# Second-norm reciprocal root: spread over partitions by a DRAM round trip instead of TensorE, with a later finish for the first up-projection

A Trainium2 kernel in raw Bass, reviewed for correctness before it was run.

## The reference

~~~python
import jax, jax.numpy as jnp
from jax import lax
import numpy as np
D_MODEL = 1024
BATCH = 1
SEQ = 1024
DEPTH = 1
DEC_BATCH = 8
DEC_SEQ = 1
PAST_LEN = 2048
PAGE_SIZE = 128
N_HEADS = 16
HEAD_DIM = 64
N_KV_HEADS = 4
GROUP = N_HEADS // N_KV_HEADS
ATTN_WIDTH = N_HEADS * HEAD_DIM
KV_WIDTH = N_KV_HEADS * HEAD_DIM
WINDOW = 128
ATTN_BLOCK = WINDOW
ATTN_SCALE = HEAD_DIM ** -0.5
NEG_BIG = -1e30
SGU_CHUNK = 128
SGU_WIDTH = D_MODEL
SGU_GROUPS = 8
SGU_GROUP_DIM = SGU_WIDTH // SGU_GROUPS
D_FF = 4 * D_MODEL
EPS = 1e-6
IN_SIZES = (SGU_WIDTH, SGU_WIDTH, ATTN_WIDTH, KV_WIDTH, KV_WIDTH, D_MODEL, D_MODEL)
IN_WIDTH = sum(IN_SIZES)
IN_OFFSETS = tuple(int(o) for o in np.cumsum(IN_SIZES)[:-1])
kernel_name = "hybrid_gated_sgu_swa_decoder_step"
def rmsnorm(x, g):
    xf = x.astype(jnp.float32)
    y = xf * lax.rsqrt(jnp.mean(xf * xf, axis=-1, keepdims=True) + EPS)
    return (y * g.astype(jnp.float32)).astype(x.dtype)
def alibi_slopes():
    h = jnp.arange(1, N_HEADS + 1, dtype=jnp.float32)
    return jnp.exp2(-8.0 * h / N_HEADS)
def in_proj(x, ln1_g, w_in):
    xn = rmsnorm(x, ln1_g)
    h = xn @ w_in
    u, v, q, k, va, ga, gb = jnp.split(h, IN_OFFSETS, axis=-1)
    u = jax.nn.gelu(u)
    v = jax.nn.gelu(v)
    lead = x.shape[:-1]
    q = q.reshape(lead + (N_KV_HEADS, GROUP, HEAD_DIM))
    k = k.reshape(lead + (N_KV_HEADS, HEAD_DIM))
    va = va.reshape(lead + (N_KV_HEADS, HEAD_DIM))
    return u, v, q, k, va, ga, gb
def sink_attend(q, k, v, dist, valid, sinks, slopes):
    s = jnp.einsum('...qhgd,...shd->...hgqs', q, k).astype(jnp.float32) * ATTN_SCALE
    s = s - slopes.reshape(N_KV_HEADS, GROUP, 1, 1) * dist.astype(jnp.float32)
    s = jnp.where(valid, s, NEG_BIG)
    sink = jnp.broadcast_to(sinks.astype(jnp.float32).reshape(N_KV_HEADS, GROUP, 1, 1), s.shape[:-1] + (1,))
    p = jax.nn.softmax(jnp.concatenate([s, sink], axis=-1), axis=-1)[..., :-1]
    return jnp.einsum('...hgqs,...shd->...qhgd', p.astype(v.dtype), v)
def swa_prompt(q, k, v, sinks, slopes):
    B, T = q.shape[0], q.shape[1]
    nb = T // ATTN_BLOCK
    qb = q.reshape(B, nb, ATTN_BLOCK, N_KV_HEADS, GROUP, HEAD_DIM)
    kb = k.reshape(B, nb, ATTN_BLOCK, N_KV_HEADS, HEAD_DIM)
    vb = v.reshape(B, nb, ATTN_BLOCK, N_KV_HEADS, HEAD_DIM)
    prev = lambda a: jnp.concatenate([jnp.zeros_like(a[:, :1]), a[:, :-1]], axis=1)
    kband = jnp.concatenate([prev(kb), kb], axis=2)
    vband = jnp.concatenate([prev(vb), vb], axis=2)
    qi = jnp.arange(ATTN_BLOCK)[:, None] + ATTN_BLOCK
    kj = jnp.arange(2 * ATTN_BLOCK)[None, :]
    diff = qi - kj
    blk = jnp.arange(nb)[:, None, None]
    key_ok = (blk * ATTN_BLOCK + kj[None] - ATTN_BLOCK) >= 0
    valid = (((diff >= 0) & (diff <= WINDOW))[None] & key_ok)[:, None, None]
    o = sink_attend(qb, kband, vband, diff, valid, sinks, slopes)
    w = min(WINDOW, T)
    return o.reshape(B, T, ATTN_WIDTH), k[:, T - w:], v[:, T - w:]
def swa_sample(q, k, v, cache_k, cache_v, sinks, slopes):
    T = q.shape[1]
    w_buf = cache_k.shape[1]
    kf = jnp.concatenate([cache_k, k], axis=1)
    vf = jnp.concatenate([cache_v, v], axis=1)
    diff = (jnp.arange(T)[:, None] + w_buf) - jnp.arange(w_buf + T)[None, :]
    valid = (diff >= 0) & (diff <= WINDOW)
    o = sink_attend(q, kf, vf, diff, valid, sinks, slopes)
    return o.reshape(q.shape[0], T, ATTN_WIDTH), kf[:, T:], vf[:, T:]
def causal_mix_matrix(sgu_w):
    mask = jnp.tril(jnp.ones((SGU_CHUNK, SGU_CHUNK), dtype=bool))
    return sgu_w * mask.astype(sgu_w.dtype)
def sgu_prompt(u, v, g, sgu_w, sgu_b):
    B, T, _ = v.shape
    nc = T // SGU_CHUNK
    vn = rmsnorm(v, g).reshape(B, nc, SGU_CHUNK, SGU_GROUPS, SGU_GROUP_DIM)
    mixed = jnp.einsum('gts,bcsgd->bctgd', causal_mix_matrix(sgu_w), vn) + sgu_b.T[None, None, :, :, None]
    return u * mixed.reshape(B, T, SGU_WIDTH)
def sgu_sample(u, v, g, sgu_w, sgu_b):
    Bd, T, _ = v.shape
    vn = rmsnorm(v, g)
    vg = vn.reshape(Bd, T, SGU_GROUPS, SGU_GROUP_DIM)
    w = causal_mix_matrix(sgu_w)[:, :T, :T]
    mixed = jnp.einsum('gts,bsgd->btgd', w, vg) + sgu_b[:, :T].T[None, :, :, None]
    return u * mixed.reshape(Bd, T, SGU_WIDTH), vn
def merge_and_ffn(x, a, b, ga, gb, w_oa, w_ob, w_out, ln2_g, w_up, w_down):
    h = jax.nn.sigmoid(ga) * (a @ w_oa) + jax.nn.sigmoid(gb) * (b @ w_ob)
    x = x + h @ w_out
    xn = rmsnorm(x, ln2_g)
    return x + jnp.square(jax.nn.relu(xn @ w_up)) @ w_down
def setup_inputs(seed: int = 0) -> dict:
    key = jax.random.key(seed)
    ks = jax.random.split(key, 20)
    nrm = lambda k, shape, scale: jax.random.normal(k, shape, jnp.float32) * scale
    gain = lambda k, shape: 1.0 + nrm(k, shape, 0.02)
    cache_shape = (DEPTH, DEC_BATCH, WINDOW, N_KV_HEADS, HEAD_DIM)
    return {
        "x_prompt": nrm(ks[0], (BATCH, SEQ, D_MODEL), 1.0),
        "x_sample": nrm(ks[1], (DEC_BATCH, DEC_SEQ, D_MODEL), 1.0),
        "cache_k_win": nrm(ks[2], cache_shape, 1.0),
        "cache_v_win": nrm(ks[3], cache_shape, 1.0),
        "ln1_g": gain(ks[4], (DEPTH, D_MODEL)),
        "w_in": nrm(ks[5], (DEPTH, D_MODEL, IN_WIDTH), D_MODEL ** -0.5),
        "sgu_norm_g": gain(ks[6], (DEPTH, SGU_WIDTH)),
        "sgu_w": nrm(ks[7], (DEPTH, SGU_GROUPS, SGU_CHUNK, SGU_CHUNK), 0.5 * SGU_CHUNK ** -0.5),
        "sgu_b": 1.0 + nrm(ks[8], (DEPTH, SGU_GROUPS, SGU_CHUNK), 0.1),
        "attn_sinks": nrm(ks[9], (DEPTH, N_HEADS), 1.0),
        "w_oa": nrm(ks[10], (DEPTH, SGU_WIDTH, D_MODEL), SGU_WIDTH ** -0.5),
        "w_ob": nrm(ks[11], (DEPTH, ATTN_WIDTH, D_MODEL), ATTN_WIDTH ** -0.5),
        "w_out": nrm(ks[12], (DEPTH, D_MODEL, D_MODEL), D_MODEL ** -0.5),
        "ln2_g": gain(ks[13], (DEPTH, D_MODEL)),
        "w_up": nrm(ks[14], (DEPTH, D_MODEL, D_FF), D_MODEL ** -0.5),
        "w_down": nrm(ks[15], (DEPTH, D_FF, D_MODEL), D_FF ** -0.5),
        "lnf_g": gain(ks[16], (D_MODEL,)),
    }
def reference(x_prompt, x_sample, cache_k_win, cache_v_win, ln1_g, w_in, sgu_norm_g, sgu_w, sgu_b,
              attn_sinks, w_oa, w_ob, w_out, ln2_g, w_up, w_down, lnf_g):
    slopes = alibi_slopes().astype(jnp.float32)
    xp, xs = x_prompt, x_sample
    kp_l, vp_l, ks_l, vs_l, sv_l = [], [], [], [], []
    for l in range(DEPTH):
        u, v, q, k, va, ga, gb = in_proj(xp, ln1_g[l], w_in[l])
        a = sgu_prompt(u, v, sgu_norm_g[l], sgu_w[l], sgu_b[l])
        b, kw, vw = swa_prompt(q, k, va, attn_sinks[l], slopes)
        xp = merge_and_ffn(xp, a, b, ga, gb, w_oa[l], w_ob[l], w_out[l], ln2_g[l], w_up[l], w_down[l])
        kp_l.append(kw)
        vp_l.append(vw)
        u, v, q, k, va, ga, gb = in_proj(xs, ln1_g[l], w_in[l])
        a, vrows = sgu_sample(u, v, sgu_norm_g[l], sgu_w[l], sgu_b[l])
        b, kw, vw = swa_sample(q, k, va, cache_k_win[l], cache_v_win[l], attn_sinks[l], slopes)
        xs = merge_and_ffn(xs, a, b, ga, gb, w_oa[l], w_ob[l], w_out[l], ln2_g[l], w_up[l], w_down[l])
        ks_l.append(kw)
        vs_l.append(vw)
        sv_l.append(vrows)
    y_prompt = rmsnorm(xp, lnf_g)
    y_sample = rmsnorm(xs, lnf_g)
    new_k_win_prompt = jnp.stack(kp_l)
    new_v_win_prompt = jnp.stack(vp_l)
    new_k_win_sample = jnp.stack(ks_l)
    new_v_win_sample = jnp.stack(vs_l)
    new_sgu_v_sample = jnp.stack(sv_l)
    return (y_prompt, y_sample, new_k_win_prompt, new_v_win_prompt, new_k_win_sample, new_v_win_sample, new_sgu_v_sample)
_drawn_inputs = setup_inputs
def setup_inputs(seed=0):
    import zlib
    import numpy as np
    out = dict(_drawn_inputs(seed))
    spreads = {}
    factors = {'ln1_g': 2.717, 'sgu_norm_g': 19.523, 'ln2_g': 3.099, 'lnf_g': 23.461, 'attn_sinks': 5.943}
    for name, (base, spread) in spreads.items():
        noise = np.random.default_rng([zlib.crc32(name.encode()), seed]).standard_normal(out[name].shape)
        drawn = base * np.exp(spread * noise) if base else spread * noise
        out[name] = __import__('jax').numpy.asarray(drawn.astype(out[name].dtype))
    for name, factor in factors.items():
        out[name] = (out[name] * factor).astype(out[name].dtype)
    return out
~~~

## The kernel before

This version passed the check below.

Parts that the change does not touch are left out, as marked.

~~~python
from contextlib import ExitStack
import concourse.bass as bass
from concourse import mybir
from concourse.alu_op_type import AluOpType as ALU
F32 = mybir.dt.float32
F32R = mybir.dt.float32r
ACT = mybir.ActivationFunctionType
ds = bass.ds
class Chain:
    def __init__(self, eng, sem):
        self.eng, self.sem, self.n, self.local, self.outer = eng, sem, 0, 0, []
    def link(self, instruction):
        instruction.then_inc(self.sem, 1)
        self.local += 1
        self.eng.wait_ge(self.sem, self.n + self.local)
    def enter(self, i, per):
        self.outer.append((self.n + self.local, per))
        self.n, self.local = self.n + self.local + i * per, 0
    def leave(self, turns):
        before, per = self.outer.pop()
        assert self.local == per, self.local
        self.n, self.local = before + turns * per, 0
def build_trunk(nc, x_prompt, x_sample, cache_k, cache_v, ln1_g, w_in, sgu_norm_g, sgu_w, sgu_b,
                sinks, w_oa, w_ob, w_out, ln2_g, w_up, w_down, lnf_g,
                y_prompt, y_sample, k_win_p, v_win_p, k_win_s, v_win_s, sgu_v_s, x_keep, xn_keep, h_keep):
    P = 128
    SEQ, D = x_prompt.shape[1], x_prompt.shape[2]
    NB = x_sample.shape[0]
    T = SEQ + NB
    NT = 3
    TN = T // NT
    KT = D // P
    NBLK = SEQ // P
    NTOK = NBLK + 1
    W, NG, HD = cache_k.shape[2], cache_k.shape[3], cache_k.shape[4]
    H = sinks.shape[1]
    HPG = H // NG
    GS = sgu_w.shape[1]
    NC = w_up.shape[2] // D
    EPS = 1e-6
    SCALE = float(HD) ** -0.5
    ROWS = [P] * NBLK + [NB]
    assert T == NT * TN and TN <= 512 and W == P and HD == 64 and HPG == 4 and GS == KT and NB * H == P
    OU, OV, OQ = 0, D, 2 * D
    OK = OQ + H * HD
    OVA = OK + NG * HD
    OGA = OVA + NG * HD
    OGB = OGA + D
    w_in, w_oa, w_ob, w_out = w_in[0], w_oa[0], w_ob[0], w_out[0]
    w_up, w_down = w_up[0], w_down[0]
    RB = [(6, NBLK, NTOK), (7, 0, 4), (6, 4, NBLK)]
    JA = 0
    JB = JA + 3 * NG
    JW = JB + KT
    NS = (JB + 3) * NT
    NU = NG * NBLK
    assert NBLK == 8 and KT == 8 and NT == 3 and NG % 2 == 0
    with ExitStack() as ctx:
        at = [(nc.sbuf_base + 31) // 32 * 32]
        def region(nbytes):
            start = at[0]
            at[0] += (nbytes + 31) // 32 * 32
            assert at[0] <= nc.sbuf_usable_end, at[0]
            return start
        def place(name, shape, dt, offset):
            return nc.alloc_sbuf_tensor_at(name, shape, dt, offset=offset)
        def sb(name, shape, dt=F32):
            n = 4
            for s in shape[1:]:
                n *= s
            return place(name, shape, dt, region(n))
        ACTB = KT * T * 4
# ... lines 73 to 85 left out
        q_st, k_hi, k_lo, v_dup = [], [], [], []
        for par, r_ in enumerate((r_2, r_3)):
            q_st.append(place(f"q_st{par}", [P, HPG, T], F32R, r_))
            k_hi.append(place(f"k_hi{par}", [P, T], F32R, r_ + 4 * HPG * T))
# ... lines 90 to 95 left out
        YS = 4
# ... lines 97 to 101 left out
        CB = NB * NG * HD * 4
# ... lines 103 to 119 left out
        HT = T // 2
        HN = HT // 2
        MH = KT // 2
        MW = MH * P
# ... lines 124 to 150 left out
        SW = 2 * P + 1
# ... lines 152 to 163 left out
        XS, XB = 5, 4 * KT * P
# ... lines 165 to 167 left out
        ps = ctx.enter_context(nc.psum_tensor("ps", [P, 8, 512], F32))
        def pset(s, rows=slice(0, P)):
            return ps[rows, 3 * s:3 * s + 3, 0:TN]
        KA = KT // 2
# ... lines 172 to 175 left out
        def turned(t):
            first = 2 + 2 * (t % 2)
            return ps[:, first:first + 2, :].rearrange("p a (k q) -> p (a k) q", q=P)
        def by3(ap):
            return ap.rearrange("p (b t) -> p b t", b=NT)
        def toks(t):
            return slice(t * P, t * P + ROWS[t])
        def sem(name):
            return ctx.enter_context(nc.semaphore(name))
# ... lines 185 to 201 left out
        o_moved = sem("o_moved")
        cache_in, dk_turned, dk_moved, dst_ready = sem("cache_in"), sem("dk_turned"), sem("dk_moved"), sem("dst_ready")
        dst_done = sem("dst_done")
        dst_moved, dprod_ready, ds_ready, dmasked, dexp = sem("dst_moved"), sem("dprod_ready"), sem("ds_ready"), sem("dmasked"), sem("dexp")
        dprobs, dp_turned, dp_moved, dpv_done, do_ready, db_ready = (sem(n) for n in ("dprobs", "dp_turned", "dp_moved", "dpv_done", "do_ready", "db_ready"))
        dbias_ready = sem("dbias_ready")
        nsink_ready = sem("nsink_ready")
        sgu_in, sgu_masked, wt_turned, wt_ready = sem("sgu_in"), sem("sgu_masked"), sem("wt_turned"), sem("wt_ready")
        gain_in = sem("gain_in")
        gate_ready, vt_turned, v_sq, v_rstd, vn_ready, mixed, mix_ready = (sem(n) for n in ("gate_ready", "vt_turned", "v_sq", "v_rstd", "vn_ready", "mixed", "mix_ready"))
        vs_stored = sem("vs_stored")
        xn_kept = [sem(f"xn_kept{n}") for n in range(XS)]
        kv_in, kv_done = sem("kv_in"), sem("kv_done")
        xn_in = {(kh, th): sem(f"xn_in{kh}{th}") for kh in range(2) for th in range(2)}
        h_added = [sem(f"h_added{m}") for m in range(8)]
        h_kept = [sem(f"h_kept{n}") for n in range(4)]
        res_in = {(kh, th): sem(f"res_in{kh}{th}") for kh in range(2) for th in range(2)}
        sq_ready, sq_added = sem("sq_ready"), sem("sq_added")
        ss_ready, var_ready, rs_ready, rb_ready, rb_moved = (sem(n) for n in ("ss_ready", "var_ready", "rs_ready", "rb_ready", "rb_moved"))
        wb_in = [sem(f"wb_in{n}") for n in range(5)]
        t_added = sem("t_added")
        s1_in, s2_in, s3_in, s4_in = sem("s1_in"), sem("s2_in"), sem("s3_in"), sem("s4_in")
        wp_hi_ready, wp_split = sem("wp_hi_ready"), sem("wp_split")
        xp_hi_ready, xp_split = sem("xp_hi_ready"), sem("xp_split")
        prod_done, out_a, out_v = sem("prod_done"), sem("out_a"), sem("out_v")
        fin_a, fin_v = sem("fin_a"), sem("fin_v")
        y_turned, y_sq, y_rstd, y_ready = (sem(n) for n in ("y_turned", "y_sq", "y_rstd", "y_ready"))
        y_stored = [sem(f"y_stored{n}") for n in range(YS)]
        gf_in = sem("gf_in")
        win_stored = sem("win_stored")
        block = ctx.enter_context(nc.Block())
        NM = 6 + 2 * NC
        HALVES = 14 * NM
        G_OB, G_V, G_U, G_GA, G_OA, G_OUT, G_UP = range(7)
        down = [g for g in range(G_UP + 1, NM, 2)]
        up = [g for g in range(G_UP, NM, 2)]
        in_place = [G_OUT] + down
        adds_up = [G_OUT] + down
        late = [G_OB, G_V, G_U, G_OUT, G_UP] + down
        by_act = [G_V, G_U, G_GA, G_OUT] + up
        by_dve = [G_OB, G_U, G_OA] + up
# ... lines 243 to 289 left out
            return quarter(x, int(i == 4), int(i == 3), n)
        def w_source(g, i, q):
            name = ("12", "11", "s2", "21", "22", "11", "12")[i]
            return wbuf[roles(g)[name]][:, :, q * 2 * P:(q + 1) * 2 * P]
        def banks(p):
            return ps[:, 2 * p:2 * p + 2, 0:HN]
        OUT_AT = ((0, 0), (0, 0), (0, 1), (1, 1), (1, 0), (1, 1), (0, 1))
        C_ORDER = ((0, 0), (1, 0), (1, 1), (0, 1))
        C_LAST = (1, 4, 5, 6)
        def out_slot(x, i, p):
            mh, th = OUT_AT[i]
            return x[:, MH * mh + p, th * HT:(th + 1) * HT].rearrange("p (b t) -> p b t", b=2)
        def c_half(x, m):
            mh, th = C_ORDER[m // 2]
            return x[:, MH * mh + 2 * (m % 2):MH * mh + 2 * (m % 2) + 2, th * HT:(th + 1) * HT]
        def c_moved(g, m):
            return moved(g, C_LAST[m // 2], 2 * (m % 2) + 1)
        FIN = {4: (0,), 5: (1,), 10: (2,), 11: (3,), 12: (4,), 13: (5, 6)}
        def finished(g, w):
            return [(g - 1, 7)] * (w == 0 and g > 0) + [(g, m) for m in FIN.get(w, ())]
        def keep_half(x, m):
            mh, th = C_ORDER[m // 2]
            row = (MH * mh + 2 * (m % 2)) * P
            return x[row:row + 2 * P, th * HT:(th + 1) * HT].rearrange("(k p) t -> p k t", p=P)
        @block.sync
        def _(sp):
            for t in range(NBLK):
                sp.dma_start(x_stage[:, t, :], x_prompt[0, t * P:(t + 1) * P, :]).then_inc(x_in[t], 16)
            sp.dma_start(x_stage[0:NB, NBLK, :], x_sample[:, 0, :]).then_inc(x_in[NBLK], 16)
            def load(j, s, two):
                sp.wait_ge(w_split, j + 1)
                for dst, src in two:
                    sp.dma_start(dst, src).then_inc(w_loaded[s], 16)
            def load_block(j, s, w, row, col):
                halves = w[ds(row, D), ds(col, P)].rearrange("(two k p) n -> two p k n", two=2, p=P)
                load(j, s, [(raw[:, s, h * KT // 2:(h + 1) * KT // 2, :], halves[h]) for h in (1, 0)])
            def keep_xn(t):
                sp.wait_ge(xn_ready, t + 1)
                sp.dma_start(xn_keep[:, toks(t)].rearrange("(k p) t -> p k t", p=P),
                             xg[t % XS][:, :, 0:ROWS[t]]).then_inc(xn_kept[t % XS], 16)
            for g in range(NG):
                j, s = 3 * g, g % 2
# ... lines 332 to 343 left out
                if g == 0:
                    with nc.allow_non_contiguous_dma(reason="gains to partitions, 4 KB"):
                        sp.dma_start(g2[:, :], ln2_g[0].rearrange("(k p) -> p k", p=P)).then_inc(small_in, 16)
                    sp.dma_start(nsink[:, :], sinks.to_broadcast([P, H])).then_inc(small_in, 16)
                    for t in range(3, NTOK):
                        keep_xn(t)
                if g in (1, 2):
                    dst, src = ((k_win_s, cache_k), (v_win_s, cache_v))[g - 1]
                    sp.dma_start(dst[0, :, 0:W - 1].rearrange("b t g d -> b (t g d)"),
                                 src[0, :, 1:W].rearrange("b t g d -> b (t g d)")).then_inc(win_stored, 16)
            with sp.Fori(0, KT // 2) as i:
                for s in range(2):
                    load_block(i * 2 + JB + s, s, w_in, 0, i * 2 * P + s * P + OGB)
            def load_quarter(g, name):
                part = {"s2": "22", "11 again": "21"}.get(name, name)
                mh, kh = int(part[0]) - 1, int(part[1]) - 1
                w, row, col = w_of[g]
                row, col = row + kh * MH * P, col + mh * MW
                sp.dma_start(wbuf[roles(g)[name[:2]]][:, :, :],
                             w[row:row + MW, col:col + MW].rearrange("(k p) n -> p k n", p=P)).then_inc(wb_loads(g, name)[0], 16)
            def bring(g, x, kept, quarter_, landed):
                kh, th = quarter_
                if quarter_ == (1, 1):
# ... lines 367 to 370 left out
                sp.dma_start(x[:, MH * kh:MH * kh + MH, cols],
                             kept[MH * P * kh:MH * P * (kh + 1), cols].rearrange("(k p) t -> p k t", p=P)).then_inc(landed[quarter_], 16)
            sp.wait_ge(pv_done, NU)
            load_quarter(0, "12")
# ... lines 375 to 379 left out
            load_quarter(0, "21")
            load_quarter(0, "22")
            for g in range(NM):
                for w in range(14):
                    if g == G_OB and w in (9, 10, 11, 12):
                        bring(g, xn, xn_keep, ((1, 0), (0, 0), (0, 1), (1, 1))[w - 9], xn_in)
                    if g == G_OA and w in (9, 10, 11, 12):
                        bring(g, res, x_keep, ((0, 0), (0, 1), (1, 0), (1, 1))[w - 9], res_in)
                    if w == 12 and g + 1 < NM:
                        sp.wait_ge(wp_split, 14 * (g + 1))
                        load_quarter(g + 1, "s2")
                    for e, m in finished(g, w):
                        if e == G_OB:
                            sp.wait_ge(*dve_done(e, m))
                            sp.dma_start(keep_half(h_keep, m), c_half(gate, m)).then_inc(h_kept[m // 2], 16)
                    if g == G_U and w == 0:
                        sp.wait_ge(vn_ready, NTOK)
                        sp.dma_start(sgu_v_s[0, :, 0, :], vn[0:NB, NBLK % 2, :]).then_inc(vs_stored, 16)
                    if w == 3:
                        sp.wait_ge(wp_split, 14 * g + 4)
                        sp.wait_ge(s3_in, 16 * (g + 1))
                        load_quarter(g, "11 again")
                    if w == 7 and g + 1 < NM:
                        sp.wait_ge(wp_split, 14 * g + 8)
                        sp.wait_ge(s2_in, s2_count(g))
                        load_quarter(g + 1, "12")
                    if w == 9 and g + 1 < NM:
                        sp.wait_ge(wp_split, 14 * g + 10)
                        sp.wait_ge(s1_in, 16 * (g + 1))
                        load_quarter(g + 1, "11")
                    if w == 10 and g + 1 < NM:
                        sp.wait_ge(s4_in, 16 * (g + 1))
                        load_quarter(g + 1, "21")
                    if w == 11 and g + 1 < NM:
                        sp.wait_ge(wp_split, 14 * g + 12)
                        load_quarter(g + 1, "22")
                    if g == G_V and w == 10:
                        sp.wait_ge(xp_split, 2 * (7 * G_V + 6))
                        sp.dma_start(gv_row[:, :], sgu_norm_g.to_broadcast([P, D])).then_inc(gain_in, 16)
                        sp.dma_start(bb[:, :, :].rearrange("p g t -> p (g t)"),
                                     sgu_b.rearrange("a g t -> a (g t)").to_broadcast([P, GS * P])).then_inc(gain_in, 16)
            sp.wait_ge(xp_split, 2 * 7 * (NM - 1))
            sp.dma_start(gf_row[:, :], lnf_g.rearrange("(a n) -> a n", a=1).to_broadcast([P, D])).then_inc(gf_in, 16)
            for t in range(NTOK):
                sp.wait_ge(y_ready, t + 1)
                dst = y_prompt[0, t * P:(t + 1) * P, :] if t < NBLK else y_sample[:, 0, :]
                sp.dma_start(dst, y_t[0:ROWS[t], t % YS, :]).then_inc(y_stored[t % YS], 16)
            for s in range(YS):
                sp.wait_ge(y_stored[s], 16 * ((NTOK + YS - 1 - s) // YS))
# ... lines 429 to 432 left out
        def _(pool):
# ... lines 434 to 447 left out
            for t in range(NTOK):
                r = ROWS[t]
                pool.wait_ge(sq_done, t + 1)
                chain.link(nc.gpsimd.tensor_scalar(var[0:r, t:t + 1], ssq[0:r, t:t + 1], 1.0 / D, EPS,
# ... lines 452 to 462 left out
                nc.gpsimd.tensor_tensor(xg[t % XS][:, :, 0:r], x_t[:, :, toks(t)],
                                        g1[:, :].unsqueeze(2).to_broadcast([P, KT, r]), ALU.mult).then_inc(xg_done, 1)
            for h in range(H):
                nc.gpsimd.memset(slopes[:, h:h + 1], 2.0 ** (-8.0 * (h + 1) / H))
# ... lines 467 to 522 left out
            def add_h(m):
                pool.wait_ge(h_kept[m // 2], 2 * 16)
                pool.wait_ge(*dve_done(G_OA, m))
                pool.dma_start(c_half(h_t, m), keep_half(h_keep, m), accum_op=ALU.add).then_inc(h_added[m], 16)
            pool.wait_ge(*wb_loads(0, "s2"))
            pool.wait_ge(*wb_loads(0, "11"))
# ... lines 529 to 547 left out
            for g in range(G_U, NM):
# ... lines 549 to 560 left out
                if g == G_OUT:
# ... lines 562 to 566 left out
                    add_square(7)
                    pool.wait_ge(var_ready, 1)
                    nc.gpsimd.tensor_tensor(rstd[:, :], var[:, :], mhalf[:, :], ALU.pow).then_inc(rs_ready, 1)
            for t in range(NTOK):
                r = ROWS[t]
# ... lines 572 to 576 left out
        def _(act):
# ... lines 578 to 611 left out
            act.wait_ge(xt_moved_v, NTOK)
            act.dma_start(x_keep.rearrange("(k p) t -> p k t", p=P), x_t[:, :, :]).then_inc(x_kept, 16)
            def bank_high(n):
                j, b = n // NT, n % NT
# ... lines 616 to 782 left out
            with nc.allow_non_contiguous_dma(reason="one number of each group"):
                act.dma_start(wt00[:, :], sgu_w[0, :, 0, 0:1].rearrange("g s -> s g").to_broadcast([NB, GS])).then_inc(gain_in, 16)
            x_high(0, 0)
            x_high(0, 1)
# ... lines 787 to 830 left out
        def _(dve):
# ... lines 832 to 836 left out
            def copy_xt(t):
                dve.wait_ge(xt_done, t + 1)
                cp(x_t[:, KA:KT, toks(t)], turned(t)[:, KA:KT, 0:ROWS[t]]).then_inc(xt_moved_v, 1)
            def scale_x(t):
                dve.wait_ge(xg_done, t + 1)
                dve.wait_ge(rstd_spread, t + 1)
                x_ = xg[t % XS][:, :, 0:ROWS[t]]
                tt(x_, x_, ps[:, 6, 0:ROWS[t]].unsqueeze(1).to_broadcast([P, KT, ROWS[t]]), ALU.mult).then_inc(xn_ready, 1)
            def low(t):
                dve.wait_ge(xhi_done, t + 1)
                tt(xn_lo[:, :, toks(t)], xg[t % XS][:, :, 0:ROWS[t]], xn_hi[:, :, toks(t)].bitcast(F32), ALU.subtract).then_inc(xn_done, 1)
            for t in range(NTOK):
                copy_xt(t)
# ... lines 850 to 884 left out
            def mask(u):
# ... lines 886 to 892 left out
                for h in range(HPG):
                    c = (h % 2) * 2 * P
                    nc.vector.tensor_tensor_reduce(
                        out=prob[:, slot, h, lo:2 * P], in0=ps[:, 3 + 2 * slot + h // 2, c + lo:c + 2 * P],
                        in1=abias[:, h, lo:2 * P], scale=-SCALE, scalar=nsink_g[:, h:h + 1],
                        op0=ALU.add, op1=ALU.min, accum_out=nmax[:, slot, h:h + 1]).then_inc(scores_masked, 1)
            def recip(u):
                dve.wait_ge(exp_done, u + 1)
                nc.vector.reciprocal(rden[:, u % 2, :], den[:, u % 2, :]).then_inc(rden_done, 1)
            def move_pt(u):
# ... lines 903 to 907 left out
                else:
                    cp(p_t[:, 0, :, :], ps[:, 3 + 2 * (u % 2), :].rearrange("p (h q) -> p h q", h=HPG)).then_inc(pt_v, 1)
            def move_v(g, n):
                dve.wait_ge(kv_turned, 3 * g + n + 1)
                if n == 1:
                    if g >= 1:
                        dve.wait_ge(tail_out, 64 * g)
                    cp(kv_tail[:, 0, :], ps[:, 7, 3 * P:4 * P]).then_inc(tail_ready, 1)
                cp(v_dup[g % 2][:, 4 * n:4 * n + 4, :],
                   ps[:, 7, :].rearrange("p (t c) -> p t c", t=4)[:, :, HD:P]).then_inc(v_moved, 1)
# ... lines 918 to 928 left out
            for u in range(NU):
# ... lines 930 to 933 left out
                if b == 2:
                    dve.wait_ge(kv_turned, 3 * g + 3)
                    cp(kv_tail[0:NB, 1, :], ps[0:NB, 7, 0:P]).then_inc(tail_ready, 1)
                if u + 1 < NU:
                    mask(u + 1)
# ... lines 939 to 958 left out
            tt(prod_t[:, :, :].rearrange("p b (g h) -> p b g h", g=NG), q_dec[:, :, :].rearrange("p b (g h) -> p b g h", g=NG),
               k_dec[:, :, :].rearrange("p g b -> p b g").unsqueeze(3).to_broadcast([HD, NB, NG, HPG]),
               ALU.mult).then_inc(dprod_ready, 1)
            split_lo(JB + 5, 1)
            dve.wait_ge(dst_done, NB)
            cp(st_sb[:, :], ps[:, 5, 0:P]).then_inc(dst_moved, 1)
            split_lo(JB + 6, 0)
            dve.wait_ge(ds_ready, 1)
            nc.vector.tensor_tensor_reduce(out=dprob[:, 0:W + 1], in0=ps[:, 4, 0:W + 1], in1=dbias[:, :],
                                           scale=-SCALE, scalar=nsink_row[:, 0:1], op0=ALU.add, op1=ALU.min,
                                           accum_out=dstat[:, 0:1]).then_inc(dmasked, 1)
            dve.wait_ge(dexp, 1)
# ... lines 971 to 974 left out
            dve.wait_ge(dp_turned, 1)
            cp(dp_t[:, :, :].rearrange("p b h -> p (b h)"), ps[:, 3, 0:P]).then_inc(dp_moved, 1)
            dve.wait_ge(dpv_done, 1)
            vb = v_dec[:, :, :].rearrange("p g b -> p b g").unsqueeze(3).to_broadcast([HD, NB, NG, HPG])
            chain.link(tt(d_o[:, :, :].rearrange("p b (g h) -> p b g h", g=NG),
                          ps[0:HD, 7, 0:P].rearrange("p (b g h) -> p b g h", b=NB, g=NG), vb, ALU.mult))
            flat = d_o[:, :, :].rearrange("p b h -> p (b h)")
            chain.link(tt(flat, ps[0:HD, 6, 0:P], flat, ALU.add))
            for par in range(2):
                last = cp(b_all[par * HD:(par + 1) * HD, :, SEQ:T], d_o[:, :, :].rearrange("p b (t r) -> p r t b", r=2)[:, par])
            last.then_inc(db_ready, 1)
            def variances(bank):
# ... lines 987 to 994 left out
                dve.wait_ge(xp_hi_ready, 2 * n + half + 1)
                tt(xp_lo[n % 2][:, two, :], x_source(n // 7, n % 7, half), xp_hi[n % 2][:, two, :].bitcast(F32),
                   ALU.subtract).then_inc(xp_split, 1)
            def out_dve(h):
                g, i = h // 14, h // 2 % 7
                if g not in adds_up and i in (0, 2, 3, 4):
                    return
                for p in (2 * (h % 2), 2 * (h % 2) + 1):
                    if g == G_OUT and i in (0, 2, 3, 4):
                        dve.wait_ge(res_in[OUT_AT[i]], 16)
                    dve.wait_ge(prod_done, 28 * g + 4 * i + p + 1)
                    slot = out_slot(c_of[g], i, p)
                    if i in (1, 5, 6):
                        dve.wait_ge(*moved(g, {1: 0, 5: 3, 6: 2}[i], p))
                    minus = i in (3, 4, 5) if g in adds_up else i == 5
                    tt(slot, slot, banks(p), ALU.subtract if minus else ALU.add).then_inc(out_v, 1)
            def finish_up(g, m):
                dve.wait_ge(*c_moved(g, m))
                c = c_half(c_of[g], m)
                th = C_ORDER[m // 2][1]
                nc.vector.scalar_tensor_tensor(
                    out=c, in0=c, scalar=0.0, in1=rstd_b[:, th * HT:(th + 1) * HT].unsqueeze(1).to_broadcast([P, 2, HT]),
                    op0=ALU.max, op1=ALU.mult).then_inc(fin_v, 1)
            def finish_a(m):
                dve.wait_ge(*act_done(G_U, m))
                a_ = c_half(mix, m)
                tt(a_, a_, c_half(gate, m), ALU.mult).then_inc(fin_v, 1)
            def finish_ob(m):
                mh, n = C_ORDER[m // 2][0], m % 2
                dve.wait_ge(*c_moved(G_OB, m))
                dve.wait_ge(gate_ready, MH * mh + 2 * n + 2)
                c = c_half(gate, m)
                tt(c, c, c_half(gate_b, m), ALU.mult).then_inc(fin_v, 1)
            def finish_oa(m):
                dve.wait_ge(*c_moved(G_OA, m))
                dve.wait_ge(*act_done(G_GA, m))
                c = c_half(h_t, m)
# ... lines 1032 to 1034 left out
            def x_sum1(g, n):
# ... lines 1036 to 1043 left out
                elif g == G_OUT:
                    dve.wait_ge(h_added[6 + n], 16)
                elif g == G_UP or g in down:
                    dve.wait_ge(*act_done(g - 1, 6 + n))
                tt(x_source(g, 5, n), b[0][0], b[0][1], ALU.subtract).then_inc(t_added, 1)
# ... lines 1049 to 1091 left out
            dve.wait_ge(gain_in, 16)
            tt(wt_dec[:, :, :], ident[0:NB, 0:NB].unsqueeze(1).to_broadcast([NB, GS, NB]),
               wt00[:, :].unsqueeze(2).to_broadcast([NB, GS, NB]), ALU.mult)
            dve.wait_ge(wt_turned, 1)
            cp(wt[:, :, :], ps[:, 6:8, :].rearrange("p a (g q) -> p (a g) q", q=P)).then_inc(wt_ready, 1)
            w_low_piece(0)
            def scale_v(t):
                r, bank = ROWS[t], 2 * (t % 2)
                dve.wait_ge(v_rstd, t + 1)
                dve.wait_ge(v_sq, t + 1)
                nc.vector.scalar_tensor_tensor(
                    out=vn[0:r, t % 2, :].rearrange("p (a b) -> p a b", a=2), in0=ps[0:r, bank:bank + 2, :],
                    scalar=rstd[0:r, t:t + 1], in1=gv_row[0:r, :].rearrange("p (a b) -> p a b", a=2),
                    op0=ALU.mult, op1=ALU.mult).then_inc(vn_ready, 1)
            def move_mixed(t):
                r, bank = ROWS[t], 4 + 2 * (t % 2)
                dve.wait_ge(mixed, t + 1)
                bias = bb[:, :, :] if t < NBLK else bb[:, :, 0:1].to_broadcast([P, GS, r])
                tt(mix[:, :, toks(t)], ps[:, bank:bank + 2, :].rearrange("p a (k q) -> p (a k) q", q=P)[:, :, 0:r],
                   bias, ALU.add).then_inc(mix_ready, 1)
            for h in range(HALVES):
                g, w = h // 14, h % 14
                if h > 0 and (g, w) != (G_U, 0):
                    out_dve(h - 1)
                if h + 1 < HALVES:
                    w_low_piece(h + 1)
                if (g, w) == (G_UP, 3):
                    for n, (bank, t0, t1) in enumerate(RB):
                        dve.wait_ge(rb_ready, n + 1)
                        w_ = min(t1 * P, T) - t0 * P
                        cp(rstd_b[:, t0 * P:t0 * P + w_], ps[:, bank, 0:w_]).then_inc(rb_moved, 1)
                    dve.wait_ge(rb_moved, len(RB))
                for e, m in finished(g, w):
                    if e in up:
                        finish_up(e, m)
                    elif e == G_OA:
                        finish_oa(m)
                    elif e == G_OB:
                        finish_ob(m)
                if g == G_OB and w >= 12:
                    if w == 13:
                        x_low(7, 0)
                        x_low(7, 1)
                elif h // 2 + 1 < 7 * NM:
                    x_low(h // 2 + 1, h % 2)
                for e, m in finished(g, w):
                    if e == G_U:
                        if m == 0:
                            dve.wait_ge(mix_ready, NTOK)
                        finish_a(m)
                sums_of_x(g, w)
                if (g, w) == (G_UP, 2):
                    dve.wait_ge(ss_ready, 1)
                    variances(6).then_inc(var_ready, 1)
                if (g, w) == (G_V, 13):
                    out_dve(h)
# ... lines 1148 to 1157 left out
            for t in range(NTOK):
                r, bank = ROWS[t], 2 * (t % 4)
                if t >= YS:
                    dve.wait_ge(y_stored[t % YS], 16 * (t // YS))
                dve.wait_ge(y_rstd, t + 1)
                nc.vector.scalar_tensor_tensor(
                    out=y_t[0:r, t % YS, :].rearrange("p (a b) -> p a b", a=2), in0=ps[0:r, bank:bank + 2, :],
                    scalar=rstd[0:r, t:t + 1], in1=gf_row[0:r, :].rearrange("p (a b) -> p a b", a=2),
                    op0=ALU.mult, op1=ALU.mult).then_inc(y_ready, 1)
        @block.tensor
        def _(pe):
# ... lines 1169 to 1171 left out
            def bank(j, n, s, b, ready=None, ks=range(KT)):
# ... lines 1173 to 1182 left out
                if k == KT - 1:
                    last.then_inc(bank_done if b < NT - 1 else job_done, 1)
            def spread_rstd(place_, t):
                r = ROWS[t]
                return mm(place_, rstd[0:r, t:t + 1].to_broadcast([r, P]), ident[0:r, 0:r], start=True, stop=True)
            pe.wait_ge(const_ready, 1)
            def spread(t):
                pe.wait_ge(rstd_done, t + 1)
                if t >= 1:
                    pe.wait_ge(xn_ready, t)
                spread_rstd(ps[:, 6, 0:ROWS[t]], t).then_inc(rstd_spread, 1)
            def keys_values(t):
                r = ROWS[t]
# ... lines 1196 to 1353 left out
            def turn_v(t):
                r, bank = ROWS[t], 2 * (t % 2)
                pe.wait_ge(*act_done(G_V, 3 if t < 4 else 7))
                pe.wait_ge(*(moved(G_V, 6, t) if t < 2 else (vn_ready, t - 1)))
# ... lines 1358 to 1360 left out
            def mix_v(t):
                r, bank = ROWS[t], 4 + 2 * (t % 2)
                pe.wait_ge(vn_ready, t + 1)
                pe.wait_ge(*(moved(G_V, 6, 2 + t) if t < 2 else (mix_ready, t - 1)))
                for g in range(GS):
                    w_ = wt[:, g, :] if t < NBLK else wt_dec[:, g, :]
                    last = mm(ps[:, bank + g // 4, (g % 4) * P:(g % 4) * P + r], vn[0:r, t % 2, g * P:(g + 1) * P], w_,
                              start=True, stop=True)
                last.then_inc(mixed, 1)
            def product(g, i, p):
# ... lines 1371 to 1381 left out
                for b in range(2):
                    for k in range(MH):
                        if p == 0 and b == 0 and k % 2 == 0:
                            pe.wait_ge(xp_split, 2 * n + k // 2 + 1)
                        for m, (w, x) in enumerate(passes):
                            last = mm(ps[:, 2 * p + b, 0:HN], w[:, (2 * n + p // 2) % 2, k, p % 2 * P:(p % 2 + 1) * P],
                                      x[n % 2][:, k, b * HN:(b + 1) * HN], start=(first and k == 0 and m == 0),
                                      stop=(k == MH - 1 and m == 2), skip_group_check=not first)
                last.then_inc(prod_done, 1)
            def turn_y(t):
                r, bank = ROWS[t], 2 * (t % 4)
                if t < 4:
                    pe.wait_ge(*moved(NM - 1, 6, t))
                else:
                    pe.wait_ge(*moved(NM - 1, 6, 3))
                    pe.wait_ge(y_ready, t - 3)
                for k in range(KT):
                    last = turn(ps[0:r, bank + k // 4, (k % 4) * P:(k % 4 + 1) * P], res[:, k, toks(t)])
                last.then_inc(y_turned, 1)
            for n in range(7 * NM):
                for p in range(4):
                    if n == 7 * NM - 1 and p == 3:
                        turn_y(0)
                        turn_y(1)
                    if n == 7 * G_UP + 1 and p == 3:
                        pe.wait_ge(rb_moved, len(RB))
                    product(n // 7, n % 7, p)
                    if n == 7 * G_V + 6 and p == 2:
                        turn_v(0)
                    if n == 7 * G_V + 6 and p == 3:
                        turn_v(1)
                        for t in range(NTOK):
                            mix_v(t)
                            if t + 2 < NTOK:
                                turn_v(t + 2)
                    if n == 7 * G_UP + 1 and p == 0:
                        pe.wait_ge(*moved(G_UP, 0, 3))
                        sums(6).then_inc(ss_ready, 1)
                    if n == 7 * G_UP + 1 and p == 1:
                        pe.wait_ge(rs_ready, 1)
                        for m, (bank, t0, t1) in enumerate(RB):
                            if m >= 2:
                                pe.wait_ge(rb_moved, m - 1)
                            for t in range(t0, t1):
                                last = spread_rstd(ps[:, bank, (t - t0) * P:(t - t0) * P + ROWS[t]], t)
                            last.then_inc(rb_ready, 1)
            for t in range(2, NTOK):
                turn_y(t)
_INS = ["x_prompt", "x_sample", "cache_k_win", "cache_v_win", "ln1_g", "w_in", "sgu_norm_g", "sgu_w", "sgu_b",
        "attn_sinks", "w_oa", "w_ob", "w_out", "ln2_g", "w_up", "w_down", "lnf_g"]
def kernel(**inputs):
    import numpy as np
    import concourse.bacc as bacc
    from concourse.bass_utils import run_bass_kernel_spmd
    nc = bacc.Bacc("TRN2", target_bir_lowering=False, num_devices=1)
    arrays, ins = {}, []
    for name in _INS:
        a = np.ascontiguousarray(inputs[name])
        arrays["in_" + name] = a
        ins.append(nc.dram_tensor("in_" + name, a.shape, mybir.dt.from_np(a.dtype), kind="ExternalInput").ap())
    xp, xs, ck = (arrays["in_" + n].shape for n in ("x_prompt", "x_sample", "cache_k_win"))
    window = min(ck[2], xp[1])
    shapes = [("y_prompt", xp), ("y_sample", xs),
              ("k_win_p", (ck[0], xp[0], window) + ck[3:]), ("v_win_p", (ck[0], xp[0], window) + ck[3:]),
              ("k_win_s", ck), ("v_win_s", ck), ("sgu_v_s", (ck[0],) + xs)]
    outs = [nc.dram_tensor("out_" + name, shape, F32, kind="ExternalOutput").ap() for name, shape in shapes]
    x_keep = nc.dram_tensor("x_keep", (xp[2], xp[1] + xs[0]), F32, kind="Internal").ap()
    kept = [nc.dram_tensor(name, (xp[2], xp[1] + xs[0]), F32, kind="Internal").ap() for name in ("xn_keep", "h_keep")]
    build_trunk(nc, *ins, *outs, x_keep, *kept)
    r = run_bass_kernel_spmd(nc, [arrays], core_ids=[0])
    return tuple(r.results[0]["out_" + name] for name, _ in shapes)
~~~

## The change

The per-token `rstd` of the second RMSNorm has to be laid along the free axis of all 128 partitions as `rstd_b`. Instead of nine TensorE spreads through PSUM banks 6 and 7 with three VectorE copies, the sync queue stores `rstd` to a small DRAM tensor `rs_keep` and loads it back as a broadcast. This takes the spread off TensorE and VectorE and removes TensorE's stall before the last quarter of product 1 of `G_UP`. The first two finishes of `G_UP` move from half-steps 4 and 5 to 6 and 7 so that the DMA latency is hidden.

~~~diff
--- before.py
+++ after.py
@@ -21,9 +21,9 @@
         assert self.local == per, self.local
         self.n, self.local = before + turns * per, 0
 def build_trunk(nc, x_prompt, x_sample, cache_k, cache_v, ln1_g, w_in, sgu_norm_g, sgu_w, sgu_b,
                 sinks, w_oa, w_ob, w_out, ln2_g, w_up, w_down, lnf_g,
-                y_prompt, y_sample, k_win_p, v_win_p, k_win_s, v_win_s, sgu_v_s, x_keep, xn_keep, h_keep):
+                y_prompt, y_sample, k_win_p, v_win_p, k_win_s, v_win_s, sgu_v_s, x_keep, xn_keep, h_keep, rs_keep):
     P = 128
     SEQ, D = x_prompt.shape[1], x_prompt.shape[2]
     NB = x_sample.shape[0]
     T = SEQ + NB
@@ -47,9 +47,8 @@
     OGA = OVA + NG * HD
     OGB = OGA + D
     w_in, w_oa, w_ob, w_out = w_in[0], w_oa[0], w_ob[0], w_out[0]
     w_up, w_down = w_up[0], w_down[0]
-    RB = [(6, NBLK, NTOK), (7, 0, 4), (6, 4, NBLK)]
     JA = 0
     JB = JA + 3 * NG
     JW = JB + KT
     NS = (JB + 3) * NT
@@ -216,9 +215,9 @@
         h_added = [sem(f"h_added{m}") for m in range(8)]
         h_kept = [sem(f"h_kept{n}") for n in range(4)]
         res_in = {(kh, th): sem(f"res_in{kh}{th}") for kh in range(2) for th in range(2)}
         sq_ready, sq_added = sem("sq_ready"), sem("sq_added")
-        ss_ready, var_ready, rs_ready, rb_ready, rb_moved = (sem(n) for n in ("ss_ready", "var_ready", "rs_ready", "rb_ready", "rb_moved"))
+        ss_ready, var_ready, rs_ready, rs_kept, rb_in = (sem(n) for n in ("ss_ready", "var_ready", "rs_ready", "rs_kept", "rb_in"))
         wb_in = [sem(f"wb_in{n}") for n in range(5)]
         t_added = sem("t_added")
         s1_in, s2_in, s3_in, s4_in = sem("s1_in"), sem("s2_in"), sem("s3_in"), sem("s4_in")
         wp_hi_ready, wp_split = sem("wp_hi_ready"), sem("wp_split")
@@ -304,10 +303,11 @@
             return x[:, MH * mh + 2 * (m % 2):MH * mh + 2 * (m % 2) + 2, th * HT:(th + 1) * HT]
         def c_moved(g, m):
             return moved(g, C_LAST[m // 2], 2 * (m % 2) + 1)
         FIN = {4: (0,), 5: (1,), 10: (2,), 11: (3,), 12: (4,), 13: (5, 6)}
+        FIN_UP = {6: (0,), 7: (1,), 10: (2,), 11: (3,), 12: (4,), 13: (5, 6)}
         def finished(g, w):
-            return [(g - 1, 7)] * (w == 0 and g > 0) + [(g, m) for m in FIN.get(w, ())]
+            return [(g - 1, 7)] * (w == 0 and g > 0) + [(g, m) for m in (FIN_UP if g == G_UP else FIN).get(w, ())]
         def keep_half(x, m):
             mh, th = C_ORDER[m // 2]
             row = (MH * mh + 2 * (m % 2)) * P
             return x[row:row + 2 * P, th * HT:(th + 1) * HT].rearrange("(k p) t -> p k t", p=P)
@@ -394,8 +394,15 @@
                             sp.dma_start(keep_half(h_keep, m), c_half(gate, m)).then_inc(h_kept[m // 2], 16)
                     if g == G_U and w == 0:
                         sp.wait_ge(vn_ready, NTOK)
                         sp.dma_start(sgu_v_s[0, :, 0, :], vn[0:NB, NBLK % 2, :]).then_inc(vs_stored, 16)
+                    if g == G_UP and w == 3:
+                        sp.wait_ge(rs_ready, 1)
+                        with nc.allow_non_contiguous_dma(reason="one number of each token, 4 KB"):
+                            sp.dma_start(rs_keep[0, 0:SEQ].rearrange("(t p) -> p t", p=P), rstd[:, 0:NBLK]).then_inc(rs_kept, 16)
+                            sp.dma_start(rs_keep[0, SEQ:T].rearrange("(p a) -> p a", a=1), rstd[0:NB, NBLK:NTOK]).then_inc(rs_kept, 16)
+                        sp.wait_ge(rs_kept, 32)
+                        sp.dma_start(rstd_b[:, :], rs_keep.to_broadcast([P, T])).then_inc(rb_in, 16)
                     if w == 3:
                         sp.wait_ge(wp_split, 14 * g + 4)
                         sp.wait_ge(s3_in, 16 * (g + 1))
                         load_quarter(g, "11 again")
@@ -1009,8 +1016,9 @@
                     minus = i in (3, 4, 5) if g in adds_up else i == 5
                     tt(slot, slot, banks(p), ALU.subtract if minus else ALU.add).then_inc(out_v, 1)
             def finish_up(g, m):
                 dve.wait_ge(*c_moved(g, m))
+                dve.wait_ge(rb_in, 16)
                 c = c_half(c_of[g], m)
                 th = C_ORDER[m // 2][1]
                 nc.vector.scalar_tensor_tensor(
                     out=c, in0=c, scalar=0.0, in1=rstd_b[:, th * HT:(th + 1) * HT].unsqueeze(1).to_broadcast([P, 2, HT]),
@@ -1114,14 +1122,8 @@
                 if h > 0 and (g, w) != (G_U, 0):
                     out_dve(h - 1)
                 if h + 1 < HALVES:
                     w_low_piece(h + 1)
-                if (g, w) == (G_UP, 3):
-                    for n, (bank, t0, t1) in enumerate(RB):
-                        dve.wait_ge(rb_ready, n + 1)
-                        w_ = min(t1 * P, T) - t0 * P
-                        cp(rstd_b[:, t0 * P:t0 * P + w_], ps[:, bank, 0:w_]).then_inc(rb_moved, 1)
-                    dve.wait_ge(rb_moved, len(RB))
                 for e, m in finished(g, w):
                     if e in up:
                         finish_up(e, m)
                     elif e == G_OA:
@@ -1402,10 +1404,8 @@
                 for p in range(4):
                     if n == 7 * NM - 1 and p == 3:
                         turn_y(0)
                         turn_y(1)
-                    if n == 7 * G_UP + 1 and p == 3:
-                        pe.wait_ge(rb_moved, len(RB))
                     product(n // 7, n % 7, p)
                     if n == 7 * G_V + 6 and p == 2:
                         turn_v(0)
                     if n == 7 * G_V + 6 and p == 3:
@@ -1416,16 +1416,8 @@
                                 turn_v(t + 2)
                     if n == 7 * G_UP + 1 and p == 0:
                         pe.wait_ge(*moved(G_UP, 0, 3))
                         sums(6).then_inc(ss_ready, 1)
-                    if n == 7 * G_UP + 1 and p == 1:
-                        pe.wait_ge(rs_ready, 1)
-                        for m, (bank, t0, t1) in enumerate(RB):
-                            if m >= 2:
-                                pe.wait_ge(rb_moved, m - 1)
-                            for t in range(t0, t1):
-                                last = spread_rstd(ps[:, bank, (t - t0) * P:(t - t0) * P + ROWS[t]], t)
-                            last.then_inc(rb_ready, 1)
             for t in range(2, NTOK):
                 turn_y(t)
 _INS = ["x_prompt", "x_sample", "cache_k_win", "cache_v_win", "ln1_g", "w_in", "sgu_norm_g", "sgu_w", "sgu_b",
         "attn_sinks", "w_oa", "w_ob", "w_out", "ln2_g", "w_up", "w_down", "lnf_g"]
@@ -1446,7 +1438,8 @@
               ("k_win_s", ck), ("v_win_s", ck), ("sgu_v_s", (ck[0],) + xs)]
     outs = [nc.dram_tensor("out_" + name, shape, F32, kind="ExternalOutput").ap() for name, shape in shapes]
     x_keep = nc.dram_tensor("x_keep", (xp[2], xp[1] + xs[0]), F32, kind="Internal").ap()
     kept = [nc.dram_tensor(name, (xp[2], xp[1] + xs[0]), F32, kind="Internal").ap() for name in ("xn_keep", "h_keep")]
-    build_trunk(nc, *ins, *outs, x_keep, *kept)
+    rs_keep = nc.dram_tensor("rs_keep", (1, xp[1] + xs[0]), F32, kind="Internal").ap()
+    build_trunk(nc, *ins, *outs, x_keep, *kept, rs_keep)
     r = run_bass_kernel_spmd(nc, [arrays], core_ids=[0])
     return tuple(r.results[0]["out_" + name] for name, _ in shapes)
~~~

## The check

The check is the build for the chip, then a run in the instruction-level simulator with its race detector on. The run must end, and the outputs must be finite and agree with the reference within bounds. The ways it can end:

A. it passes
B. a data race: two accesses to the same memory (SBUF, PSUM or DRAM) that nothing orders, a PSUM bank conflict among them
C. a semaphore race: a wait that different increments can meet, or an increment or clear that is not ordered with a wait and can change what the wait sees
D. deadlock or hang: instructions wait on each other for ever, whether the build finds the cycle, the simulator stops, or the run times out
E. NaN or inf turns up in an output or on the way
F. wrong values: finite, but they differ from the reference by more than the check allows
G. a read of memory that was never written or still holds another tile's data, or an access out of bounds
H. the build refuses the kernel: no space, an operand or instruction that the hardware rules do not allow, or a check of the builder such as low-precision accumulation
I. the chip stops the program with an error

## The review, before the run

**Bank 6 around the variance (least trusted).** At `n == 7 * G_UP + 1`, after `product(..., p=0)`, TensorE runs `sums(6).then_inc(ss_ready, 1)`. VectorE reads the result in step (G_UP, 2): `dve.wait_ge(ss_ready, 1)` then `variances(6).then_inc(var_ready, 1)`. TensorE continues with p=1, 2 and 3. `product(..., 3)` writes `ps[:, 2 * p + b, 0:HN]`, which is banks 6 and 7, columns 0 to 257. That covers the columns the sums occupy.

Before the change, `pe.wait_ge(rs_ready, 1)` after p=1 and `pe.wait_ge(rb_moved, len(RB))` before p=3 put that write behind the variance read. Both waits are deleted, and no wait on `var_ready` or `rs_ready` replaces them on TensorE.

The waits that remain could order the pair only through a VectorE count reached after `variances(6)`:
- `xp_split`: at p=0 the highest value is 2n+2 = 14·G_UP+4. It is reached by `x_low(7*G_UP+1, 1)` in step 1, before the variance.
- `wp_split`: the second weight half of product 1 is also number 14·G_UP+4. It comes from `w_low_piece(h + 1)` in step 2, which VectorE issues before `variances(6)`.
- The previous tenant of banks 6 and 7 is `moved(G_UP, 0, 3)`. `out_dve` returns for i=0 because `G_UP` is not in `adds_up`, so this move is not VectorE's. TensorE already waits on it before the sums.
- VectorE's first out-move of product 1 is `out_dve(h - 1)` in step 3, after the variance. Product 1, p=3 has no reason to wait for it.

The VectorE read and the TensorE overwrite of bank 6 therefore have no edge between them. Two products normally pass first, so the values may survive, but only timing protects them. The PSUM page of the Trainium skill says that a TensorE write and a VectorE read of one bank and quadrant must be guarded by a semaphore. The head of `product` is not shown, but it would need a wait specific to this point.

**DRAM round trip.** `sp.wait_ge(rs_ready, 1)` follows GpSimd's `pow`. Two stores give 32 on `rs_kept`, and `sp.wait_ge(rs_kept, 32)` needs both in full before the broadcast load. Safe.

**Shapes.** `(t p) -> p t` gives [128, 8] against `rstd[:, 0:NBLK]`. The tail is [8, 1] on both sides. Token order t·128+p matches the columns of `rstd_b`. `rs_keep` is (1, 1032), and its `to_broadcast` follows the form of `sinks`. The 4-byte runs sit under the non-contiguous allowance, and 1,024 runs are far below the descriptor limit.

**`rstd_b`.** It has one DMA writer. The shown reader `finish_up` waits `rb_in` 16. Its placement is hidden, but the load comes after GpSimd's `pow`, which follows the VectorE variance, so earlier VectorE uses are ordered.

**`rstd` reuse.** The final norm rewrites it long after `rb_in` has gated every up-projection, so the stores have finished reading.

**Deadlock.** `rs_ready` needs TensorE through product 1 p=0, ScalarE and VectorE through step 2 and GpSimd. None needs a load that SP issues after this point. VectorE first blocks on `rb_in` in step 6.

**`FIN_UP`.** The order of m is unchanged and every user of `finished` sees the same steps, so done counts hold. The next job's first x is split in steps 12 and 13, after m=0 and 1 finish.

**Numerics.** `rstd` moves as exact fp32. No concern.

Chances: A 17%, B 74%, C 1%, D 3%, E 1%, F 2%, G 1%, H 1%, I 0%.

Forecast: B.

## The result

The version failed with a data race.

~~~text
PsumBankConflict: PSUM bank conflict (core 0): PE WRITE(ps) and the earlier DVE READ(ps) both use PSUM bank 6, partitions 0-31, and nothing orders them: the earlier instruction is DVE instruction #898 and engine PE is only synchronized with DVE instructions through #894. Two engines may not access one 2048-byte PSUM bank within the same 32-partition quadrant at the same time, reads included and whether or not their bytes overlap (here partitions 0-7 on DVE and 0-127 on PE): the bank is one single-ported RAM per partition and the hardware does not arbitrate. On trn2 the NEFF runs to completion and NRT reports TRAINIUM_NC_ERROR_TYPE_PSUM_COLLISION (NRT_EXEC_COMPLETED_WITH_ERR, code 1004), a colliding read can return corrupted data and a colliding Activation or DVE write is mostly dropped; measured for every pairing of a PE write, an Activation read or write and a DVE read or write in one block, clean across quadrants and across banks. Order the two with a semaphore wait, or put them on different banks. (neuron-cc's scheduler fences such pairs, in a pass concourse does not run; Tile serializes the accesses to each PSUM bank.)
Prior Instruction I-5022 : DVE TensorScalarPtr out=[dt.float32@var_107_set+8:[[9, 8], [1, 1]]] in=[dt.float32@ps_set+3080:[[4096, 8], [1, 1]], 0.0009765625, 0.000001] op0=AluOpType.mult reverse0=False op1=AluOpType.add reverse1=False apply_transpose=False is_tensor_scalar_addr=False is_scalar_tensor_tensor=False is_tensor_tensor_scan=False negate_second_output=False  update:S[var_ready]++1
Current Instruction I-13510 :  PE Matmult wait:S[out_a]>=84 out=[dt.float32@ps_set+3072:[[4096, 128], [1, 258]]] in=[dt.float32r@xp_hi1_134_set:[[2064, 128], [1, 258]], dt.float32r@wp_hi_100_set+1152:[[2048, 128], [1, 128]]] start_tensor_calc=True stop_tensor_calc=False tile_size=(128, 128) tile_position=(0, 0) 
~~~

## The repair

A later version passed the same check. Against the failing version:

~~~diff
--- before.py
+++ after.py
@@ -1399,18 +1399,20 @@
                     pe.wait_ge(y_ready, t - 3)
                 for k in range(KT):
                     last = turn(ps[0:r, bank + k // 4, (k % 4) * P:(k % 4 + 1) * P], res[:, k, toks(t)])
                 last.then_inc(y_turned, 1)
             for n in range(7 * NM):
                 for p in range(4):
                     if n == 7 * NM - 1 and p == 3:
                         turn_y(0)
                         turn_y(1)
+                    if n == 7 * G_UP + 1 and p == 3:
+                        pe.wait_ge(var_ready, 1)
                     product(n // 7, n % 7, p)
                     if n == 7 * G_V + 6 and p == 2:
                         turn_v(0)
                     if n == 7 * G_V + 6 and p == 3:
                         turn_v(1)
                         for t in range(NTOK):
                             mix_v(t)
                             if t + 2 < NTOK:
                                 turn_v(t + 2)
~~~

## Why

**The fault.** The change deleted the only waits that held TensorE's next use of PSUM bank 6 behind VectorE's read of it, and put nothing in their place.

In code order, around the second product of `G_UP` (`n == 7 * G_UP + 1`, which is n = 43):

- After `product(..., 0)`, TensorE runs `sums(6).then_inc(ss_ready, 1)`, which writes bank 6.
- VectorE waits `dve.wait_ge(ss_ready, 1)` and runs `variances(6).then_inc(var_ready, 1)`, which reads bank 6.
- TensorE goes on with p = 1 (banks 2 and 3), p = 2 (banks 4 and 5) and p = 3. The last writes `ps[:, 2 * p + b, 0:HN]`, which for b = 0 is bank 6.

In the earlier version, `pe.wait_ge(rs_ready, 1)` stood after p = 1. `rs_ready` comes from GpSimd's `pow`, which follows `pool.wait_ge(var_ready, 1)`, so TensorE was behind the variance read through GpSimd. `pe.wait_ge(rb_moved, len(RB))` before p = 3 guarded the spread copies. Both went with the spread, although the variance read stayed.

**The tool's message.** Each partition of `ps` holds 8 × 512 = 4096 elements.

- The DVE read `ps_set+3080` is bank 6, column 8 (3080 − 6 × 512), on 8 partitions. It multiplies by 0.0009765625, which is 1/1024, adds 0.000001 and carries `S[var_ready]++1`. It is the variance of the last token tile.
- The PE write `ps_set+3072` covers bank 6, columns 0 to 257. Its weight offset is 1152 = 1024 + 128, which gives `p // 2 = 1` and `p % 2 = 1`, so p = 3 with k = 0. Its x operand is `xp_hi1`, which agrees with odd n.

The write therefore covers the very word that the read takes.

PE is synchronized only through DVE instruction #894 and the read is #898. The waits shown in `product` fit this. The highest `xp_split` value is 2 × 43 + 2 = 88, reached by the `x_low` of step (G_UP, 1). `w_low_piece(h + 1)` of step 2 also stands before `variances(6)`. Which instruction #894 is cannot be read off, because part of that step is left out.

**The repair.** It adds only these two lines:

`if n == 7 * G_UP + 1 and p == 3:`
`pe.wait_ge(var_ready, 1)`

`var_ready` is raised by the last variance instruction, the one the message names. TensorE now starts the overwrite of banks 6 and 7 only after that read has completed. This cures the race: the wait is on the reader's completion, and it stands just before the first conflicting write. p = 1 and p = 2 touch other banks, so they can still overlap the variance.

The wait adds no cycle of waits. The variance needs `ss_ready`, which TensorE raises after p = 0, and the wait comes later. The repaired version passed.

The DRAM round trip, `FIN_UP`, `rb_in` and the store of `rstd` are unchanged by the repair and passed with it. They are not the fault.

**Not settled.** The runs do not show whether the two accesses would coincide in time, or whether the variance would come out wrong.

## On a chip

It can do harm on a chip: the PSUM page of the Trainium skill says that a TensorE write and a VectorE read of one bank and quadrant at the same time raise `PSUM_COLLISION`, end the run with status 1004 and mostly give the reader wrong data. By the code, if TensorE's write came wholly first, the variance would be taken from a matmul product instead of the sums. Whether the timing brings either about is not run.

## The review in hindsight

The review named the cause and the right letter. The deciding step was to ask what the deleted TensorE waits on `rs_ready` and, before p = 3, on `rb_moved` had ordered besides the spread they belonged to: "Both waits are deleted, and no wait on `var_ready` or `rs_ready` replaces them on TensorE."

It then worked out the waits that were left, `xp_split` and `wp_split`, and found that both can be met before `variances(6)`. It also ruled out the first VectorE output move of that product. The message agrees: PE was synchronized through #894 and the read was #898.

It kept a reserve because the head of `product` is left out, and argued that a wait specific to this point would have to stand there. The places it closed as safe (the round trip, `rstd_b`, `FIN_UP`, deadlock) all passed unchanged in the repaired version.

## What to carry to other kernels

When a change removes a stage between two engines, list every pair of accesses that the stage's waits ordered, directly and through a third engine, before deleting them. A wait put there for one buffer may be the only edge that protects another: here `rs_ready` also kept TensorE behind the variance read of bank 6. For each PSUM bank that stays in use, find the wait that holds the next TensorE write behind the last VectorE or ScalarE access. If none is left, wait on that access's own completion semaphore just before that write.
